# Adaptive-norm transformer layer: long convolution, attention, two gated feed-forward blocks

A Trainium2 kernel in Tile, and a series of changes to it. Each change is traced through the code, then its result is given.

The kernel keeps two token streams, 512 and 256 columns wide, in SBUF and runs a modulated feed-forward, a DFT-based convolution beside attention, and a second feed-forward. Python generators are advanced word by word from `START` and `SCHEDULE`, so modulation, normalization and matrix work are interleaved in the traced code. Float32 operands are split into a high and a low part, and `mm3` adds three TensorE products in PSUM; the first feed-forward forms most gate and up products from seven block products. Large SBUF tiles are cut into blocks by `Arena` and `Ring`, while PSUM tiles rotate over two slots of tag "two" and four of tag "one". Tile derives the semaphore waits for these tiles from the order in which the code reads and writes them.

## The inputs

The reference program's inputs, by name, type and shape:

~~~text
x: float32 [1, 512, 1024]
c: float32 [1, 1024]
ctx: float32 [1, 256, 1024]
c_ctx: float32 [1024]
ada_w: float32 [1, 1024, 9216]
ada_b: float32 [1, 9216]
norm_g: float32 [1, 3, 1024]
ffn_w_gate: float32 [1, 2, 1024, 2816]
ffn_w_up: float32 [1, 2, 1024, 2816]
ffn_w_down: float32 [1, 2, 2816, 1024]
w_in: float32 [1, 1024, 3072]
w_out: float32 [1, 1024, 1024]
hyena_conv_w: float32 [1, 3, 1536]
hyena_conv_b: float32 [1, 1536]
filt_w1: float32 [1, 33, 64]
filt_b1: float32 [1, 64]
filt_w_inner: float32 [1, 2, 64, 64]
filt_b_inner: float32 [1, 2, 64]
filt_sin_freq: float32 [1, 64]
filt_w_out: float32 [1, 64, 1024]
hyena_bias: float32 [1, 512]
diff_lambda: float32 [1, 4, 64]
diff_subln_g: float32 [1, 128]
final_g: float32 [1024]
~~~

## The kernel

This version passes the check below. Parts that the changes do not touch are left out, as marked.

~~~python
import math
import numpy as np
import concourse.bass as bass
import concourse.tile as tile
from concourse import mybir
from concourse.masks import make_identity
from concourse._compat import with_exitstack
from contextlib import ExitStack
F32 = mybir.dt.float32
F32R = mybir.dt.float32r
AF = mybir.ActivationFunctionType
ALU = mybir.AluOpType
AX = mybir.AxisListType
PSUM = bass.MemoryType.PSUM
P = 128
D = 1024
KT = D // P
TL = 512
TC = 256
TT = TL + TC
FF = 2816
NFT = FF // P
GROUPS = (5, 6, 7, 4)
GROUPS1 = (4, 2, 4, 4, 4, 4)
PACE = {"p": 0.2, 2: 0.35, 4: 1.6}
HT = TT // 2
ADA = range(2, 8)
N_FIRST = 2
DH = 512
HC = 256
NL = 512
HEADS = 4
EPS = 1e-6
SUB_EPS = 1e-5
LAM_INIT = 0.8 - 0.6 * math.exp(0.0)
ARENA_R, ARENA_R2, ARENA_F = 28672, 8192, 18496
GAP = 64
R2_AT = ARENA_R + GAP
U_AT, A_AT = 6144, 18432
SMALL, ZONE_F = 2049, 7008
START = """
x P P A P x Apv Av Av M P R0g Av Apv R0v M R0v Agpv Bg x R0v R1 Agpv B Ev M Bg B Ap R1g R1 Bv f0 R0 f0 M Av R0
# ... lines 43 to 45 left out
SIDE = (4, 2)
SCHEDULE = """
# ... lines 48 to 55 left out
PC = {}
# ... lines 57 to 63 left out
NPC = _n
class Arena:
    def __init__(self, ap, words, zone=0):
        self.parts, self.clock = [(0, words, ap)], 0
        self.words, self.zone = words, zone
        self.free = [(0, words - zone, 0)] + ([(words - zone, words, 0)] if zone else [])
        self.low = words
    def extend(self, ap, at, words):
        self.parts.append((at, at + words, ap))
        self.free = sorted(self.free + [(at, at + words, 0)])
    def view(self, a, b):
        for s, e, ap in self.parts:
            if s <= a and b <= e:
                return ap[:, a - s:b - s]
        raise MemoryError("block across parts")
    def get(self, words, at=None):
        words = (words + 7) // 8 * 8
        small = words < SMALL and self.zone > 0
        best = None
        segs = self.free
        runs = []
        for s, e, t in segs:
            if runs and runs[-1][-1][1] == s:
                runs[-1].append((s, e, t))
            else:
                runs.append([(s, e, t)])
        for run in runs:
            lo, hi = run[0][0], run[-1][1]
            if hi - lo < words:
                continue
            for start in (lo, hi - words):
                t = max(tt for s, e, tt in run if s < start + words and e > start)
                inside = start >= self.words - self.zone and self.zone > 0
                key = (small != inside, hi - lo != words, t)
                if best is None or key < best[0]:
                    best = (key, start)
        if at is not None:
            cover = sum(max(0, min(e, at + words) - max(s, at)) for s, e, _ in segs)
            best = (None, at) if cover == words else None
        if best is None:
            raise MemoryError(f"arena: no {words} words in {segs}")
        a, b = best[1], best[1] + words
        rest = []
        for s, e, t in segs:
            if e <= a or s >= b:
                rest.append((s, e, t))
                continue
            if s < a:
                rest.append((s, a, t))
            if e > b:
                rest.append((b, e, t))
        self.free = sorted(rest)
        self.low = min(self.low, sum(e - s for s, e, _ in self.free))
        return Block(self, a, b)
    def put(self, *blocks):
        for b in blocks:
            ar = b.arena
            ar.clock += 1
            ar.free = sorted(ar.free + [(b.a, b.b, ar.clock)])
class Block:
    def __init__(self, arena, a, b):
        self.arena, self.a, self.b = arena, a, b
    def v(self, *dims):
        n = math.prod(dims)
        assert n <= self.b - self.a
        ap = self.arena.view(self.a, self.a + n)
        if len(dims) == 1:
            return ap
        names = "abcde"[:len(dims)]
        kw = {x: d for x, d in zip(names[1:], dims[1:])}
        return ap.rearrange(f"p ({' '.join(names)}) -> p {' '.join(names)}", **kw)
class Ring:
    def __init__(self, arena, n, words):
        self.blocks = [arena.get(words) for _ in range(n)]
        self.i = 0
    def next(self):
        self.i += 1
        return self.blocks[(self.i - 1) % len(self.blocks)]
@with_exitstack
def dit_layer(ctx: ExitStack, tc: tile.TileContext, a, out):
    nc = tc.nc
    V, S, G, T = nc.vector, nc.scalar, nc.gpsimd, nc.tensor
    const = ctx.enter_context(tc.tile_pool(name="const", bufs=1))
    dram = ctx.enter_context(tc.tile_pool(name="dram", bufs=1, space=bass.MemoryType.DRAM))
    ps = ctx.enter_context(tc.tile_pool(name="ps", bufs=1, space=PSUM))
    def bank2(name):
        return ps.tile([P, 1024], F32, tag="two", name=name, bufs=2)
    def bank1(name):
        return ps.tile([P, 512], F32, tag="one", name=name, bufs=4)
    prm = const.tile([P, NPC], F32, name="prm")
    nc.sync.dma_start(prm, a["prm"])
    def pc(name, i=0, n=1):
        s = PC[name][0] + i
        return prm[:, s:s + n]
    ident = const.tile([P, P], F32, name="ident")
    make_identity(nc, ident)
    ones_d = const.tile([P, P], F32, name="ones_d")
    V.memset(ones_d, 1.0 / D)
    ones_e = const.tile([P, P], F32, name="ones_e")
    V.memset(ones_e, 1.0 / P)
    eps_t = const.tile([P, 2], F32, name="eps_t")
    V.memset(eps_t[:, 0:1], EPS)
    V.memset(eps_t[:, 1:2], SUB_EPS)
    cs = const.tile([P, KT, 2], F32, name="cs")
    cs4 = const.tile([P, KT, 4], F32R, name="cs4")
    cs0 = const.tile([P, KT, 4], F32, name="cs0")
    V.memset(cs0, 0.0)
    mod = const.tile([P, 2, 9, KT], F32, name="mod")
    gsc = const.tile([P, 2, 3, KT], F32, name="gsc")
    hg = const.tile([P, 2, 2, KT], F32, name="hg")
    A = Arena(const.tile([P, ARENA_F], F32, name="arena_f"), ARENA_F, ZONE_F)
    R = Arena(const.tile([P, ARENA_R], F32R, name="arena_r"), ARENA_R)
    sL_b, sC_b = A.get(KT * TL), A.get(KT * TC)
    sL, sC = sL_b.v(KT, TL), sC_b.v(KT, TC)
    def s_seg(seg):
        t0, n, st = seg
        return sL[:, :, t0:t0 + n] if st == 0 else sC[:, :, t0 - TL:t0 - TL + n]
    r_raw, r_h, r_l = Ring(A, 2, 2048), Ring(R, 3, 1024), Ring(R, 3, 1024)
    aux = {"lo": V, "ew": G}
    def take(parts, word):
        name = word.rstrip("gvp")
        aux["plain"] = "p" in word[len(name):]
        aux["lo"], aux["ew"] = G if "g" in word[len(name):] else V, V if "v" in word[len(name):] else G
        next(parts[name])
        aux["lo"], aux["ew"] = V, G
    def split(hi, lo, src, eng=V):
        S.copy(hi, src)
        eng.tensor_tensor(out=lo, in0=src, in1=hi.bitcast(F32), op=ALU.subtract)
    def stream(src, width=1024):
        raw = r_raw.next()
        nc.sync.dma_start(raw.v(2 * width), src)
        res = []
        for c in range(2):
            h, l = r_h.next().v(width), r_l.next().v(width)
            split(h, l, raw.v(2, width)[:, c, :], aux["lo"])
            res.append((h, l))
        return res
    def mm3(out_, lh, ll, rh, rl, start, stop):
        T.matmul(out_, lh, rh, start=start, stop=False)
        T.matmul(out_, lh, rl, start=False, stop=False)
        T.matmul(out_, ll, rh, start=False, stop=stop)
    def finish_mods(j, st, src):
        s0 = PC["ada_b"][0] + 8 * j
        V.tensor_tensor(out=mod[:, st, j, :], in0=src, in1=prm[:, s0:s0 + 8], op=ALU.add)
        if j % 3 == 1:
            n = j // 3
            V.scalar_tensor_tensor(out=gsc[:, st, n, :], in0=mod[:, st, j, :], scalar=1.0,
                                   in1=pc("g", 8 * n, 8), op0=ALU.add, op1=ALU.mult)
        if j in (2, 8):
            V.tensor_scalar(out=hg[:, st, j // 8, :], in0=mod[:, st, j, :], scalar1=0.5, scalar2=None, op0=ALU.mult)
    def first_mods(ring, slots, rows):
        banks = []
        def products():
            for i in range(KT):
                t = bank1(f"ada_a{i}")
                banks.append(t)
                for c in range(2):
                    h, l = slots[c]
                    w = ring.next().v(1024)
                    nc.sync.dma_start(w, a["ada01"][2 * i + c])
# ... lines 224 to 228 left out
                    for k in range(4):
                        for vec, x in terms:
                            T.matmul(t[0:4, 0:256], vec[:, 4 * c + k, :], x[:, 256 * k:256 * k + 256],
                                     start=c + k == 0 and x is terms[0][1], stop=c + k == 4 and x is terms[-1][1])
                    yield
        def places():
            for i in range(KT):
                t = banks[i]
                row, red_b = rows.next().v(256)[0:4], A.get(8)
                red = red_b.v(2, 4)[:, :, 0:2]
# ... lines 239 to 243 left out
                for j in range(2):
                    V.tensor_scalar(out=mod[:, :, j, i], in0=red[:, j, :], scalar1=pc("ada_b", 8 * j + i),
                                    scalar2=None, op0=ALU.add)
                V.tensor_scalar(out=gsc[:, :, 0, i], in0=mod[:, :, 1, i], scalar1=1.0, scalar2=pc("g", i),
                                op0=ALU.add, op1=ALU.mult)
# ... lines 249 to 251 left out
    def ada_sum(j, st, acc):
        red_b = A.get(KT)
        red = red_b.v(KT)
        for half in range(2):
            pt = bank1(f"ada_ps{j}_{st}{half}")
            for n in range(4):
                T.transpose(pt[:, n * P:(n + 1) * P], acc[:, (4 * half + n) * P:(4 * half + n + 1) * P], ident)
            V.tensor_reduce(out=red[:, 4 * half:4 * half + 4], in_=pt.rearrange("p (n k) -> p n k", k=P),
                            axis=AX.X, op=ALU.add)
        finish_mods(j, st, red)
        A.put(red_b)
    def ada_steps(js):
        ring = Ring(A, 2, D)
        for j in js:
            streams = (0, 1) if j < 5 else (0,)
            acc_b = [A.get(D) for _ in streams]
            for k in range(KT):
                w = ring.next().v(D)
                nc.sync.dma_start(w, a["ada"][j - 2, :, k, :])
                for st in streams:
                    acc, sc = acc_b[st].v(D), cs[:, k, st:st + 1]
                    if k == 0:
                        V.tensor_scalar(out=acc, in0=w, scalar1=sc, scalar2=None, op0=ALU.mult)
                    else:
                        V.scalar_tensor_tensor(out=acc, in0=w, scalar=sc, in1=acc, op0=ALU.mult, op1=ALU.add)
                    yield
            for st in streams:
                ada_sum(j, st, acc_b[st].v(D))
                A.put(acc_b[st])
                yield
        A.put(*ring.blocks)
    def rinv_of(mean_ps, eps_col, n, tmp=A):
        rb, tb = tmp.get(n), tmp.get(n)
        r, t = rb.v(n), tb.v(n)
        e = eps_t[:, eps_col:eps_col + 1]
        S.activation(r, mean_ps, AF.Abs_reciprocal_sqrt, bias=e)
        V.scalar_tensor_tensor(out=t, in0=mean_ps, scalar=e, in1=r, op0=ALU.add, op1=ALU.mult)
        V.scalar_tensor_tensor(out=t, in0=t, scalar=-0.5, in1=r, op0=ALU.mult, op1=ALU.mult)
        V.scalar_tensor_tensor(out=r, in0=t, scalar=1.5, in1=r, op0=ALU.add, op1=ALU.mult)
        tmp.put(tb)
        return rb
    def rms_sum(seg, n_add=KT, tmp=A, eng=V):
        s, n = s_seg(seg), seg[1]
        acc_b, sq = tmp.get(n), [tmp.get(n) for _ in range(2)]
        S.activation(acc_b.v(n), s[:, 0, :], AF.Square)
        for k in range(1, KT):
            S.activation(sq[k % 2].v(n), s[:, k, :], AF.Square)
            if k < n_add:
                eng.tensor_tensor(out=acc_b.v(n), in0=acc_b.v(n), in1=sq[k % 2].v(n), op=ALU.add)
        return [acc_b] + (sq if n_add == KT else [sq[(KT - 1) % 2], sq[KT % 2]]), n_add
    def rms_rinv(seg, name, blocks, n_add, tmp=A):
        n = seg[1]
        m = bank1(f"ms_{name}")[:, :n]
        left = KT - n_add
        for i, b in enumerate(blocks[:1 + left]):
            T.matmul(m, ones_d, b.v(n), start=i == 0, stop=i == left)
        A.put(*blocks)
        return rinv_of(m, 0, n, tmp)
    def modulate(seg, nidx, uh, ul, k, y, rb):
# ... lines 311 to 320 left out
    def adaln(seg, nidx, u, name):
        n = seg[1]
        sums = rms_sum(seg)
        yield
        rb = rms_rinv(seg, name, *sums)
        yield
        ys = Ring(A, 3, n)
        for k in range(KT):
            y = ys.next().v(n)
            modulate(seg, nidx, *u(), k, y, rb)
            if k == KT - 1:
                A.put(rb, *ys.blocks)
            if k % 2:
                yield
    MAGIC = 12582912.0
# ... lines 336 to 338 left out
    PI_LO = 3.1415925
    kspec_d = dram.tile([2, 2, P, 4, HC], F32, name="kspec_d")
    def dft_fwd(fw, xs, ft, t):
        for par in range(2):
            fh, fl = [w.rearrange("p (m t f) -> p m t f", m=2, t=2) for w in fw[par]]
            for trig in range(2):
                o = t[par][:, trig * HC:(trig + 1) * HC]
                for m in range(2):
                    xh, xl = xs(par, trig, m)
                    mm3(o, fh[:, m, trig, ft * P:(ft + 1) * P], fl[:, m, trig, ft * P:(ft + 1) * P], xh, xl,
                        m == 0, m == 1)
        return t
    def combine(t, lo, hi):
        eb = A.get(2 * HC)
        e = eb.v(2 * HC)
        S.copy(e, t[0])
        V.tensor_tensor(out=lo, in0=t[1], in1=e, op=ALU.add)
        V.tensor_tensor(out=hi, in0=e, in1=t[1], op=ALU.subtract)
        A.put(eb)
# ... lines 358 to 425 left out
    def ffn(idx, n_tok, segs, tail_segs, u_b, uh, ul, places, wd_at, side, before_last, first):
        act_b = Ring(A, 2, n_tok)
        f0 = 0
        for g, nf in enumerate(GROUPS):
            last = g == len(GROUPS) - 1
            ah_b, al_b = [R.get(nf * n_tok, x) for x in places(g, nf)]
            ah, al = ah_b.v(nf, n_tok), al_b.v(nf, n_tok)
            for fi in range(nf):
# ... lines 434 to 453 left out
                side(f0 + fi)
            if last:
                A.put(*act_b.blocks)
            def down(i, wh, wl, d, seg):
                t0, n, st = seg
                t = bank1(f"dn{idx}{g}{i}{d}")[:, :n]
                for f in range(nf):
                    mm3(t, wh[:, f, :], wl[:, f, :], ah[:, f, t0:t0 + n], al[:, f, t0:t0 + n], f == 0, f == nf - 1)
                dst = s_seg(seg)[:, d, :]
                V.scalar_tensor_tensor(out=dst, in0=t, scalar=hg[:, st, idx, d:d + 1], in1=dst,
                                       op0=ALU.mult, op1=ALU.add)
            wsrc = [a["wd"][(f0 * P * D + dp * nf * P * 256):(f0 * P * D + (dp + 1) * nf * P * 256)]
                    .rearrange("(p x) -> p x", p=P) for dp in range(4)]
            if not last:
                for dp in range(4):
                    wgt = stream(wsrc[dp], nf * P)
# ... lines 470 to 475 left out
            else:
# ... lines 477 to 483 left out
                after = before_last()
                for i, seg in enumerate(tail_segs):
                    for d in range(KT):
                        if i and d == 0:
                            yield
                        down(i, wdh[:, d // 2, d % 2], wdl[:, d // 2, d % 2], d, seg)
                        if i == len(tail_segs) - 1 and d == KT - 1:
                            A.put(ah_b, al_b, *wd_b)
                        if i:
                            yield
                    after(i)
            f0 += nf
    def macaron1(u_b, uh, ul, pre, act_b, side, steps):
        NP0 = GROUPS1[0]
        x_b = [R.get(1024, A_AT + 12 * 2 * HT), R.get(1024, R2_AT + 6144), R.get(1024, R2_AT + 7168)]
        slots = [(b.v(2, 512)[:, 0, :], b.v(2, 512)[:, 1, :])
                 for b in x_b + r_h.blocks[::-1] + r_l.blocks[::-1]]
        NS = len(slots)
        ab = R.get(2 * 4 * TT, R2_AT)
        acts = {}
        def act_views(nf):
            return [ab.v(2, 4, TT)[:, i, 0:nf, :] for i in range(2)]
        acts[0] = act_views(NP0)
        ah, al = acts[0]
        for f in range(NP0):
            if f == 0:
                pg, pu = [t[:, :TT] for t in pre]
            else:
                wgt = stream(a["wgu0"][f])
                pg, pu = bank2(f"g0{f}")[:, :TT], bank2(f"u0{f}")[:, :TT]
                for m, pp in enumerate((pg, pu)):
                    wh, wl = [w.rearrange("p (k f) -> p k f", k=KT) for w in wgt[m]]
# ... lines 516 to 523 left out
            side(f)
        t_b = [[R.get(4 * HT, A_AT + (2 * i + j) * 4 * HT) for j in range(2)] for i in range(3)]
        def blk(kh, th):
            return [w[:, 4 * kh:4 * kh + 4, HT * th:HT * th + HT] for w in (uh, ul)]
        b11, b12, b21, b22 = blk(0, 0), blk(0, 1), blk(1, 0), blk(1, 1)
        t1, t2, t3 = [[b.v(4, HT) for b in x] for x in t_b]
        t4 = b12
        def token_sums():
            z_ = A.get(2 * HT)
            x, y, z = [b.v(2, HT) for b in act_b.blocks + [z_]]
            def sub(eng, o, p, q, op=ALU.subtract):
                p, q = [w.bitcast(F32) if w.dtype == F32R else w for w in (p, q)]
                eng.tensor_tensor(out=o, in0=p, in1=q, op=op)
            for q in range(2):
                c = slice(2 * q, 2 * q + 2)
                p11, p12, p21, p22 = [[w[:, c, :] for w in b] for b in (b11, b12, b21, b22)]
                sub(G, z, p12[1], p11[1])
                sub(V, x, p12[0], p11[0])
                sub(G, y, p22[0], p12[0])
                sub(V, x, x, z, ALU.add)
                split(t1[0][:, c, :], t1[1][:, c, :], x)
                yield
                sub(G, z, p22[1], p12[1])
                sub(V, x, p22[0], x)
                sub(V, x, x, p22[1], ALU.add)
                split(t2[0][:, c, :], t2[1][:, c, :], x)
                yield
                sub(V, y, y, z, ALU.add)
                split(t3[0][:, c, :], t3[1][:, c, :], y)
                if q:
                    A.put(z_)
                yield
                sub(V, x, p21[0], x)
                sub(V, x, x, p21[1], ALU.add)
                split(t4[0][:, c, :], t4[1][:, c, :], x)
                yield
        units, order = [], []
        f0, done = 0, 0
        for g, nf in enumerate(GROUPS1):
            last = g == len(GROUPS1) - 1
            if g:
                for pr in range(nf // 2):
                    for m in range(2):
                        units.append(a["wgu1"][(f0 - NP0) // 2 + pr, m])
                        order += [("p", (g, pr, m, j), len(units) - 1) for j in range(7)]
            n_d = min(KT, 2048 // (nf * P))
            for d in range(KT):
# ... lines 571 to 576 left out
        def load(u):
            if u < len(units):
                raws[u] = r_raw.next()
                nc.sync.dma_start(raws[u].v(2048)[:, :units[u].shape[1]], units[u])
        s_r = [A.get(512) for _ in range(2)]
        sv = [b.v(512) for b in s_r]
        def source(i):
            kind, arg, u = order[i]
            if kind == "d":
                g, nf, d, dd = arg
                return raws[u].v(2048)[:, dd * nf * P:(dd + 1) * nf * P], []
            a11, a12, a21, a22 = [raws[u].v(4, 512)[:, k, :] for k in range(4)]
            j = arg[3]
            src = (a11, sv[1], a21, sv[0], a12, a22, sv[1])[j]
            sums = {1: [(sv[0], a21, a22, ALU.add), (sv[1], sv[0], a11, ALU.subtract)],
                    2: [(a21, a11, a21, ALU.subtract)], 6: [(sv[1], a12, sv[1], ALU.subtract)]}.get(j, [])
            return src, sums
        def sums_of(i):
            if i < len(order):
                for o, p, q, op in source(i)[1]:
                    V.tensor_tensor(out=o, in0=p, in1=q, op=op)
        def cast(i):
            u = order[i][2]
            if i == 0 or order[i - 1][2] != u:
                load(u + 1)
            src = source(i)[0]
            S.copy(slots[i % NS][0][:, :src.shape[1]], src)
        def low(i):
            src = source(i)[0]
            h, l = [w[:, :src.shape[1]] for w in slots[i % NS]]
            V.tensor_tensor(out=l, in0=src, in1=h.bitcast(F32), op=ALU.subtract)
        st = {}
        def product(g, pr, m, j, slot):
            if j == 0:
                st["ab"], st["cd"] = bank2(f"ab{g}{pr}{m}"), bank2(f"cd{g}{pr}{m}")
            at = (0, 1, 2, 3, 0, 2, 3)[j]
            o = st["cd" if at > 1 else "ab"][:, 512 * (at % 2):512 * (at % 2) + HT]
            bh, bl = (b11, t2, t3, t1, b21, t4, b22)[j]
            wh, wl = [w.rearrange("p (k f) -> p k f", k=4) for w in slot]
            for k in range(4):
                terms = ((wh, bh), (wh, bl), (wl, bh))
                for n, (w, b) in enumerate(terms):
                    T.matmul(o, w[:, k, :], b[:, k, :], start=j < 4 and k + n == 0, stop=k == 3 and n == 2,
                             skip_group_check=True)
        def after_product(g, pr, m, j, banks):
            pa, pb, pc_, pd = [banks[i // 2][:, 512 * (i % 2):512 * (i % 2) + HT] for i in range(4)]
            act = [b.v(2, HT) for b in act_b.blocks]
            ah, al = acts[g]
            def out(i, t, src=None):
                o = act[i][:, t, :]
                if m == 0:
                    S.activation(o, o if src is None else src, AF.Silu)
                else:
                    V.tensor_tensor(out=o, in0=src, in1=o, op=ALU.mult)
            def add(i, t, p, q):
                if m == 0:
                    V.tensor_tensor(out=act[i][:, t, :], in0=p, in1=q, op=ALU.add)
                    out(i, t)
                else:
                    w = st["w_r"].next().v(HT)
                    V.tensor_tensor(out=w, in0=p, in1=q, op=ALU.add)
                    out(i, t, w)
            if "u_r" not in st:
                st["u_r"], st["w_r"] = Ring(A, 2, HT), Ring(A, 2, HT)
            u_r, w_r = st["u_r"], st["w_r"]
            if j == 0:
                st["u"] = u_r.next().v(HT)
                S.copy(st["u"], pa)
            elif j == 1:
                V.tensor_tensor(out=st["u"], in0=pb, in1=st["u"], op=ALU.add)
            elif j == 2:
                st["w"] = act[1][:, 1, :] if m == 0 else w_r.next().v(HT)
                V.tensor_tensor(out=st["w"], in0=pc_, in1=st["u"], op=ALU.add)
            elif j == 3:
                V.tensor_tensor(out=st["w"], in0=pd, in1=st["w"], op=ALU.add)
                out(1, 1, st["w"])
            elif j == 4:
                out(0, 0, pa)
            elif j == 5:
                add(1, 0, pc_, st["u"])
                if m:
                    split(ah[:, 2 * pr + 1, :], al[:, 2 * pr + 1, :], act_b.blocks[1].v(TT))
            else:
                add(0, 1, pd, st["u"])
                if m:
                    split(ah[:, 2 * pr, :], al[:, 2 * pr, :], act_b.blocks[0].v(TT))
        def down(g, nf, d, slot, seg):
            t0, n, strm = seg
            t = bank1(f"dn0{g}{d}{strm}")[:, :n]
            ah, al = acts[g]
            wh, wl = [w[:, :nf * P].rearrange("p (f d) -> p f d", f=nf) for w in slot]
            fs = [f for i in range(nf // 2) for f in (2 * i + 1, 2 * i)] if g else range(nf)
            for f in fs:
                mm3(t, wh[:, f, :], wl[:, f, :], ah[:, f, t0:t0 + n], al[:, f, t0:t0 + n], f == fs[0], f == fs[-1])
            return t
        def after_down(t, d, seg):
            dst = s_seg(seg)[:, d, :]
            V.scalar_tensor_tensor(out=dst, in0=t, scalar=hg[:, seg[2], 0, d:d + 1], in1=dst, op0=ALU.mult, op1=ALU.add)
        LA = NS - 1
        load(0)
        for i in range(LA):
            sums_of(i)
            cast(i)
            low(i)
        sums, paced = token_sums(), [0.0]
        pending, n = None, len(order)
        def pace(share):
            paced[0] += share
            while paced[0] >= 1:
                paced[0] -= 1
                next(steps, None)
        for i, (kind, arg, u) in enumerate(order):
            last = kind == "d" and arg[0] == len(GROUPS1) - 1
            slot = slots[i % NS]
            if kind == "p":
                if arg[3] == 0:
                    acts[arg[0]] = act_views(GROUPS1[arg[0]])
                product(*arg, slot)
                post = lambda arg=arg, banks=(st["ab"], st["cd"]): after_product(*arg, banks)
            else:
                g, nf, d, _ = arg
                if pending and d == 0:
                    pending()
                    pending = None
                ts = [(down(g, nf, d, slot, seg), d, seg) for seg in ((SEG_L,) if last else (SEG_L, SEG_C))]
                post = lambda ts=ts: [after_down(*x) for x in ts]
            ahead = i + LA
            if ahead < n:
                cast(ahead)
                sums_of(ahead + 1)
            if pending:
                pending()
            if ahead < n:
                low(ahead)
            pending = post
            if kind == "d" and arg[0] == 0:
                next(sums, None)
            elif not last:
                pace(PACE["p" if kind == "p" else arg[1]])
        pending()
        for _ in steps:
            raise ValueError("modulations left")
        assert next(sums, 0) == 0
        A.put(*st["u_r"].blocks, *st["w_r"].blocks, *s_r, *act_b.blocks)
        R.put(*u_b, *[b for x in t_b for b in x])
        yield
        for i in range(n - KT, n):
            g, nf, d, _ = order[i][1]
            after_down(down(g, nf, d, slots[i % NS], SEG_C), d, SEG_C)
            if d == KT - 1:
                R.put(ab, *x_b)
            yield
    SEG_L, SEG_C = (0, TL, 0), (TL, TC, 1)
    SEG_A, SEG_B = (0, TL // 2, 0), (TL // 2, TL // 2, 0)
    S.activation(cs.rearrange("p k s -> p s k"), pc("c", 0, 16).rearrange("p (s k) -> p s k", s=2), AF.Silu)
    split(cs4[:, :, 0:2], cs4[:, :, 2:4], cs)
    S.copy(cs0[:, :, 0:2], cs)
    u_b = [R.get(KT * TT, U_AT + i * KT * TT) for i in range(2)]
# ... lines 735 to 737 left out
    with tc.tile_pool(name="early", bufs=1) as early:
        E = Arena(early.tile([P, ARENA_R2], F32, name="arena_e"), ARENA_R2)
        ada_ring, rows = Ring(E, 3, 1024), Ring(E, 1, 256)
        spare = r_raw.blocks[1]
        ada_ring.blocks += [Block(A, spare.a + i * 1024, spare.a + (i + 1) * 1024) for i in range(2)]
        y_r = [Ring(E, 2, TL), Ring(E, 2, TC)]
        slots = [(r_h.blocks[2].v(1024), r_l.blocks[2].v(1024)), [b.v(KT * TT)[:, KT * TT - 1024:] for b in u_b]]
        first = {}
        def load_x():
            for i in range(2):
                nc.sync.dma_start(sL[:, 4 * i:4 * i + 4, :], a["xT"][:, 4 * i:4 * i + 4, :])
                yield
            nc.sync.dma_start(sC, a["ctxT"])
            yield
        def first_norm(i):
            seg = (SEG_L, SEG_C)[i]
            sums = rms_sum(seg, tmp=E, eng=aux["ew"])
            yield
            rb = rms_rinv(seg, f"a{i}", *sums, tmp=E)
            yield
            for k in range(KT):
                y = y_r[i].next().v(seg[1])
                modulate(seg, 0, uh, ul, k, y, rb)
                yield
        def first_weights():
            first["w"] = [[w.rearrange("p (k f) -> p k f", k=KT) for w in x] for x in stream(a["wgu0"][0])]
            yield
        def first_tile(i):
            t0, n, _ = (SEG_L, SEG_C)[i]
            for k in range(KT):
                for m in range(2):
                    if m not in first:
                        first[m] = bank2(f"gu0{m}")
                    wh, wl = first["w"][m]
                    mm3(first[m][:, t0:t0 + n], wh[:, k, :], wl[:, k, :], uh[:, k, t0:t0 + n], ul[:, k, t0:t0 + n],
                        k == 0, k == KT - 1)
                yield
        prods, places = first_mods(ada_ring, slots, rows)
        parts = {"x": load_x(), "A": prods, "M": places, "P": filter_mlp(), "R0": first_norm(0), "R1": first_norm(1),
                 "E": first_weights(), "f0": first_tile(0), "f1": first_tile(1), "B": spec}
        for word in START.split():
            take(parts, word)
        for name, g in parts.items():
            assert name == "B" or next(g, 0) == 0, name
    R.extend(ctx.enter_context(tc.tile_pool(name="late", bufs=1)).tile([P, ARENA_R2], F32R, name="arena_r2"),
             R2_AT, ARENA_R2)
    steps = ada_steps(ADA)
    def side(f):
        for _ in range(SIDE[f] if f < len(SIDE) else 0):
            next(spec)
        if f == len(SIDE) - 1:
            assert next(spec, 0) == 0
        for _ in range((2, 6, 6, 4)[f]):
            next(steps)
    rest = macaron1(u_b, uh, ul, [first[m] for m in range(2)], act_b, side, steps)
    next(rest)
    u_b = [R.get(KT * TT, U_AT + i * KT * TT) for i in range(2)]
    uh, ul = u_b[0].v(KT, TT), u_b[1].v(KT, TT)
    def proj(pp, h, l, t0, n):
        h, l = [w.rearrange("p (k f) -> p k f", k=KT) for w in (h, l)]
        for k in range(KT):
            mm3(pp, h[:, k, :], l[:, k, :], uh[:, k, t0:t0 + n], ul[:, k, t0:t0 + n], k == 0, k == KT - 1)
    yhy_d = dram.tile([4, P, TL], F32, name="yhy_d")
    def hy_tile(i, wgt, dst):
        t = bank1(f"hy_ps{i}")
        proj(t, wgt[0], wgt[1], 0, TL)
        w0 = PC["conv_w"][0]
        S.activation(dst, t, AF.Identity, scale=prm[:, w0 + 12 + i:w0 + 13 + i], bias=pc("conv_b", i))
        V.scalar_tensor_tensor(out=dst[:, 1:], in0=t[:, :TL - 1], scalar=prm[:, w0 + i:w0 + i + 1],
                               in1=dst[:, 1:], op0=ALU.mult, op1=ALU.add)
        V.scalar_tensor_tensor(out=dst[:, :TL - 1], in0=t[:, 1:], scalar=prm[:, w0 + 24 + i:w0 + 25 + i],
                               in1=dst[:, :TL - 1], op0=ALU.mult, op1=ALU.add)
    dft_b = {}
    def dft_load():
        for n, at in (("e", A_AT), ("o", A_AT + 4096), ("t", A_AT + 6144)):
            dft_b[n] = [R.get(1024, at), R.get(1024, at + 1024)]
        raw = r_raw.next()
# ... lines 815 to 823 left out
    def hy_in(half):
# ... lines 825 to 827 left out
        for c2 in range(2):
            ct = 2 * half + c2
            x_b = [A.get(TL) for _ in range(2)]
            wgt = stream(a["win"][ct])
            for i in range(2):
                hy_tile(4 * (i + 1) + ct, wgt[i], x_b[i].v(TL))
            V.tensor_tensor(out=uc[:, c2].rearrange("p e m -> p m e"),
                            in0=x_b[0].v(TL // 2, 2), in1=x_b[1].v(TL // 2, 2), op=ALU.mult)
            A.put(*x_b)
            yield
    def hy_fwd(half):
        h = hy[half]
        uc = h["u"].v(2, 2, TL // 2)
        ut_b = [R.get(4 * HC, A_AT + 2048 + i * 4 * HC) for i in range(2)]
        uth, utl = [b.v(4, HC) for b in ut_b]
        for e in range(2):
# ... lines 844 to 851 left out
        for ft in range(2):
            fw = [[b.v(1024) for b in dft_b[n]] for n in "eo"]
            t = bank2(f"dft_u{half}{ft}")
            h["t"].append(dft_fwd(fw, lambda par, trig, m: (uth[:, 2 * par + m, :], utl[:, 2 * par + m, :]),
                                  ft, [t[:, 0:512], t[:, 512:1024]]))
            if ft:
# ... lines 858 to 884 left out
    def hy_x0(half):
        wgt = stream(a["win"][4 + half])
        hy[half]["x"] = []
        for c2 in range(2):
            x0_b = A.get(TL)
            hy_tile(2 * half + c2, wgt[c2], x0_b.v(TL))
            hy[half]["x"].append(x0_b)
            yield
# ... lines 893 to 924 left out
    STK_AT = (A_AT, A_AT + 4096, A_AT, U_AT + 8192)
    def rotated(t, x):
        rope = late["rope"].v(2, TL)
        raw_b, sw_b = A.get(TL), A.get(TL)
        raw, sw = raw_b.v(TL), sw_b.v(TL)
        S.copy(raw, t)
        V.tensor_tensor(out=x, in0=t, in1=rope[:, 0, :], op=ALU.mult)
        V.stream_shuffle(sw, raw, mask)
        aux["ew"].tensor_tensor(out=sw, in0=sw, in1=rope[:, 1, :], op=ALU.mult)
        V.tensor_tensor(out=x, in0=x, in1=sw, op=ALU.add)
        A.put(raw_b, sw_b)
# ... lines 936 to 1075 left out
    def wo_evac(t, d, seg):
        dst = s_seg(seg)[:, d, :]
        V.scalar_tensor_tensor(out=dst, in0=t, scalar=mod[:, 0, 5, d:d + 1], in1=dst, op0=ALU.mult, op1=ALU.add)
    def yhy_load():
        late["yhy"] = [R.get(4 * TL, A_AT + 4096 + i * 4 * TL) for i in range(2)]
        yhy_h, yhy_l = [b.v(4, TL) for b in late["yhy"]]
        for c in range(2):
            raw = r_raw.next()
            for ct in range(2):
                nc.sync.dma_start(raw.v(4, TL)[:, ct, :], yhy_d[2 * c + ct])
            split(yhy_h[:, 2 * c:2 * c + 2, :], yhy_l[:, 2 * c:2 * c + 2, :], raw.v(4, TL)[:, 0:2, :], aux["lo"])
        late["users"] = 2
        yield
    def wo(group, half):
# ... lines 1090 to 1094 left out
        for rw in range(2):
            res = stream(a["wout"][group, rw])
            for c, wgt in enumerate(res):
                wh, wl = [w.rearrange("p (d k f) -> p d k f", d=2, k=4) for w in wgt]
                for d2 in range(2):
# ... lines 1100 to 1103 left out
                    wo_evac(t, d, seg)
                    if d == KT - 1 and group:
                        A.put(*yat[half])
                    elif d == KT - 1:
                        late["users"] -= 1
                        if not late["users"]:
                            A.put(*late["yhy"])
                    yield
    def norm2(half):
        if not half:
            late["u"] = [R.get(KT * TL, U_AT + i * KT * TL) for i in range(2)]
        yield from adaln((SEG_A, SEG_B)[half], 2, lambda: [b.v(KT, TL) for b in late["u"]], f"c{half}")
    def first_tiles():
        late["act"] = A.get(N_FIRST * TL)
# ... lines 1118 to 1132 left out
    def norm_c():
        for i, _ in enumerate(adaln(SEG_C, 1, lambda: (uh, ul), "b1")):
            if i == 5:
                A.put(sC_b)
            yield
    parts = {"Z": rest, "G": adaln(SEG_L, 1, lambda: (uh, ul), "b0"), "D": dft_load(), "C": norm_c(), "L": lam_prep(), "J": yhy_load(), "F": first_tiles()}
    for i in range(2):
        parts.update({f"I{i}": hy_in(i), f"T{i}": hy_fwd(i), f"S{i}": hy_spec(i), f"X{i}": hy_x0(i),
                      f"Y{i}": hy_out(i), f"V{i}": values(i), f"H{i}": wo(0, i), f"W{i}": wo(1, i), f"N{i}": norm2(i)})
    for h in range(HEADS):
        parts.update({f"Q{h}": qk(h), f"K{h}": stack_qk(h)})
        for q in range(4):
            parts.update({f"s{h}{q}": scores(h, q), f"w{h}{q}": weights(h, q)})
        for i in range(2):
            parts.update({f"a{h}{i}": attend(h, i), f"n{h}{i}": head_norm(h, i)})
    words = SCHEDULE.split()
    last_u, last_q, last_w, last_a = (max(i for i, w in enumerate(words) if w[0] in ws) for ws in ("IXQV", "Q", "w", "a"))
    for i, word in enumerate(words):
        take(parts, word)
        if i == last_u:
            A.put(*u_b)
        if i == last_q:
            A.put(late["rope"])
        if i == last_w:
            A.put(*late["p"][1].blocks, *late["z"].blocks, late["lam"])
        if i == last_a:
            A.put(*late["p"][0].blocks, *late["a"])
    for name, g in parts.items():
        if name != "F":
            assert next(g, 0) == 0, name
    u_b = late["u"]
    uh, ul = u_b[0].v(KT, TL), u_b[1].v(KT, TL)
    steps = ada_steps(range(8, 9))
    def before1():
        def after(i):
            seg = (SEG_A, SEG_B)[i]
            n = seg[1]
            s = s_seg(seg)
            sums = rms_sum(seg, KT - i)
            yb = A.get(KT * n)
            y = yb.v(KT, n)
            for k in range(KT):
                if k % 4 == 1:
                    S.activation(y[:, k, :], s[:, k, :], AF.Copy, scale=pc("fg", k))
            rb = rms_rinv(seg, f"f{i}", *sums)
            for k in range(KT):
                if k % 4 == 1:
                    G.tensor_tensor(out=y[:, k, :], in0=y[:, k, :], in1=rb.v(n), op=ALU.mult)
                else:
                    V.scalar_tensor_tensor(out=y[:, k, :], in0=s[:, k, :], scalar=pc("fg", k), in1=rb.v(n),
                                           op0=ALU.mult, op1=ALU.mult)
                if k % 4 == 3:
                    nc.sync.dma_start(out[i, k // 4], y[:, k - 3:k + 1, :])
            A.put(rb, yb)
        return after
    for _ in ffn(1, TL, [SEG_L], [SEG_A, SEG_B], u_b, uh, ul,
                 lambda g, nf: (A_AT, A_AT + nf * TL), R2_AT, lambda f: [next(steps, None) for _ in range(4)], before1, parts["F"]):
        pass
def _cols(v):
    return np.ascontiguousarray(np.asarray(v, np.float32).reshape(-1, P).T)
def _shape_constants():
    f32 = np.float32
    perm = np.concatenate([np.arange(0, NL, 2), np.arange(1, NL, 2)])
    t = np.linspace(0.0, 1.0, NL, dtype=f32)[:, None]
    omega = (f32(2.0 * math.pi / NL) * np.arange(NL, dtype=f32))[:, None]
    bands = np.linspace(1e-4, 15, 16, dtype=f32)[None, :]
    ang = (omega * bands).astype(f32)
    emb = np.concatenate([t, np.cos(ang.astype(np.float64)), -np.sin(ang.astype(np.float64))], axis=-1).astype(f32)
    embT = np.zeros((P, NL // 2), f32)
    embT[:33], embT[64:97] = np.split(emb[perm].T, 2, axis=1)
    deltas = np.abs(np.linspace(math.log(1e-2) / 1.5, math.log(1e-2) / 0.3, DH, dtype=f32))
    decay = np.exp((-t * deltas).astype(np.float64)).astype(f32)
# ... lines 1205 to 1214 left out
    cols = np.tile(np.arange(64), TL // 64).astype(f32)
# ... lines 1216 to 1225 left out
def _layout(i):
    f = {k: np.asarray(v) for k, v in i.items()}
    prm = np.zeros((P, NPC), np.float32)
    def put(name, v):
        prm[:v.shape[0], PC[name][0]:PC[name][1]] = v
# ... lines 1231 to 1239 left out
    put("fb", np.tile(np.concatenate([f["filt_b1"][0][:, None], f["filt_b_inner"][0].T], axis=1), (2, 1)))
    put("freq", np.tile(f["filt_sin_freq"][0][:, None], (2, 1)))
# ... lines 1242 to 1253 left out
    for name, wd, groups in (("wd1", f["ffn_w_down"][0, 0], GROUPS1), ("wd", f["ffn_w_down"][0, 1], GROUPS)):
        parts, f0 = [], 0
        for nf in groups:
            n_d = 2 if name == "wd" else min(KT, 2048 // (nf * P))
            x = wd[f0 * P:(f0 + nf) * P].reshape(nf, P, KT // n_d, n_d, P).transpose(2, 1, 3, 0, 4)
            parts.append(x.reshape(-1))
            f0 += nf
        w[name] = np.concatenate(parts)
# ... lines 1262 to 1273 left out
def kernel(**inputs):
# ... lines 1275 to 1278 left out
    for name, x in _layout(inputs).items():
        arrays[f"in_{name}"] = x
        args[name] = nc.dram_tensor(f"in_{name}", x.shape, F32, kind="ExternalInput").ap()
    o = nc.dram_tensor("out_T", (2, 2, P, 4, 256), F32, kind="ExternalOutput").ap()
# ... lines 1283 to 1288 left out
~~~

## The check

Each version is built for the chip and then run in the instruction-level simulator with its race detector on. The run must end, and the outputs must be finite and agree with the reference within bounds. A version can fail by a data race (a PSUM bank conflict among them), a semaphore race, a deadlock, NaN or inf, wrong values, a read of memory that it has not written, or a refusal by the build. The simulator fills memory that was never written with NaN and refuses most reads of bytes that still belong to an earlier tile. Tile gives a tile its slot at its first write; tiles of one tag take their slots in the order in which the code first writes them, while other ready work may be reordered; a deadlock over slots is found when the kernel is built.

## Change 1, to the kernel above

~~~diff
--- before.py
+++ after.py
@@ -1162,7 +1162,6 @@
             assert next(g, 0) == 0, name
     u_b = late["u"]
     uh, ul = u_b[0].v(KT, TL), u_b[1].v(KT, TL)
-    steps = ada_steps(range(8, 9))
     def before1():
         def after(i):
             seg = (SEG_A, SEG_B)[i]
@@ -1186,7 +1185,7 @@
             A.put(rb, yb)
         return after
     for _ in ffn(1, TL, [SEG_L], [SEG_A, SEG_B], u_b, uh, ul,
-                 lambda g, nf: (A_AT, A_AT + nf * TL), R2_AT, lambda f: [next(steps, None) for _ in range(4)], before1, parts["F"]):
+                 lambda g, nf: (A_AT, A_AT + nf * TL), R2_AT, lambda f: None, before1, parts["F"]):
         pass
 def _cols(v):
     return np.ascontiguousarray(np.asarray(v, np.float32).reshape(-1, P).T)
~~~

This removes the late `ada_steps(range(8, 9))` generator and passes the second `ffn` a side function that does nothing, leaving `ADA` as printed. Two things are to be checked: whether `hg[:, 0, 1, :]` is still written by a `finish_mods` call with j = 8 before `down` in `ffn` reads it, and whether every `A.get` in `ffn` and `before1` still finds room in the arena's altered free list.

`finish_mods` stores halved gates with `out=hg[:, st, j // 8, :]` under `if j in (2, 8)`, so j = 2 fills index 0 and j = 8 fills index 1. `ada_sum` calls it once per j and stream, for the j that `ada_steps(js)` is given. `ADA = range(2, 8)` ends at 7. The deleted `ada_steps(range(8, 9))` supplied j = 8, for stream 0, and with it the write of `hg[:, 0, 1, :]`.

The second `ffn` is called with idx 1, and its segments have st = 0. Its `down` passes `scalar=hg[:, st, idx, d:d + 1]`, which is `hg[:, 0, 1, d]`. The j = 8 write that preceded this read is gone, so the gate column is read as memory never filled.

The deleted generator took `Ring(A, 2, D)`, one `acc_b` and one `red_b`: 2048 + 1024 + 8 words. With nine yields and four calls per f, it had returned them all at f = 4, before `before_last()`. The diff adds no request to `A`. The unwritten gate stops the version.

Verdict: it reads memory that it has not written, or goes out of bounds.

Result: the version read memory that it had not written, or went out of bounds.

~~~text
RuntimeError: Attempt to read data for sbuf tensor hg_83 (id: 16) accessed memory that's uninitialized
~~~

## Change 2, to the kernel above

~~~diff
--- before.py
+++ after.py
@@ -22,9 +22,8 @@
 NFT = FF // P
 GROUPS = (5, 6, 7, 4)
 GROUPS1 = (4, 2, 4, 4, 4, 4)
-PACE = {"p": 0.2, 2: 0.35, 4: 1.6}
 HT = TT // 2
-ADA = range(2, 8)
+ADA = range(2, 9)
 N_FIRST = 2
 DH = 512
 HC = 256
@@ -274,11 +273,12 @@
                         V.tensor_scalar(out=acc, in0=w, scalar1=sc, scalar2=None, op0=ALU.mult)
                     else:
                         V.scalar_tensor_tensor(out=acc, in0=w, scalar=sc, in1=acc, op0=ALU.mult, op1=ALU.add)
+                if k % 2:
                     yield
             for st in streams:
                 ada_sum(j, st, acc_b[st].v(D))
-                A.put(acc_b[st])
-                yield
+            A.put(*acc_b)
+            yield
         A.put(*ring.blocks)
     def rinv_of(mean_ps, eps_col, n, tmp=A):
         rb, tb = tmp.get(n), tmp.get(n)
@@ -496,8 +496,7 @@
     def macaron1(u_b, uh, ul, pre, act_b, side, steps):
         NP0 = GROUPS1[0]
         x_b = [R.get(1024, A_AT + 12 * 2 * HT), R.get(1024, R2_AT + 6144), R.get(1024, R2_AT + 7168)]
-        slots = [(b.v(2, 512)[:, 0, :], b.v(2, 512)[:, 1, :])
-                 for b in x_b + r_h.blocks[::-1] + r_l.blocks[::-1]]
+        slots = [(b.v(2, 512)[:, 0, :], b.v(2, 512)[:, 1, :]) for b in r_h.blocks + r_l.blocks + x_b]
         NS = len(slots)
         ab = R.get(2 * 4 * TT, R2_AT)
         acts = {}
@@ -618,8 +617,9 @@
                 for n, (w, b) in enumerate(terms):
                     T.matmul(o, w[:, k, :], b[:, k, :], start=j < 4 and k + n == 0, stop=k == 3 and n == 2,
                              skip_group_check=True)
-        def after_product(g, pr, m, j, banks):
-            pa, pb, pc_, pd = [banks[i // 2][:, 512 * (i % 2):512 * (i % 2) + HT] for i in range(4)]
+        def after_product(g, pr, m, j):
+            pa, pb = [st["ab"][:, 512 * i:512 * i + HT] for i in range(2)]
+            pc_, pd = [st["cd"][:, 512 * i:512 * i + HT] for i in range(2)]
             act = [b.v(2, HT) for b in act_b.blocks]
             ah, al = acts[g]
             def out(i, t, src=None):
@@ -665,7 +665,7 @@
             t = bank1(f"dn0{g}{d}{strm}")[:, :n]
             ah, al = acts[g]
             wh, wl = [w[:, :nf * P].rearrange("p (f d) -> p f d", f=nf) for w in slot]
-            fs = [f for i in range(nf // 2) for f in (2 * i + 1, 2 * i)] if g else range(nf)
+            fs = [f for i in range(nf // 2) for f in (2 * i + 1, 2 * i)]
             for f in fs:
                 mm3(t, wh[:, f, :], wl[:, f, :], ah[:, f, t0:t0 + n], al[:, f, t0:t0 + n], f == fs[0], f == fs[-1])
             return t
@@ -678,13 +678,8 @@
             sums_of(i)
             cast(i)
             low(i)
-        sums, paced = token_sums(), [0.0]
+        sums = token_sums()
         pending, n = None, len(order)
-        def pace(share):
-            paced[0] += share
-            while paced[0] >= 1:
-                paced[0] -= 1
-                next(steps, None)
         for i, (kind, arg, u) in enumerate(order):
             last = kind == "d" and arg[0] == len(GROUPS1) - 1
             slot = slots[i % NS]
@@ -692,12 +687,9 @@
                 if arg[3] == 0:
                     acts[arg[0]] = act_views(GROUPS1[arg[0]])
                 product(*arg, slot)
-                post = lambda arg=arg, banks=(st["ab"], st["cd"]): after_product(*arg, banks)
+                post = lambda arg=arg: after_product(*arg)
             else:
                 g, nf, d, _ = arg
-                if pending and d == 0:
-                    pending()
-                    pending = None
                 ts = [(down(g, nf, d, slot, seg), d, seg) for seg in ((SEG_L,) if last else (SEG_L, SEG_C))]
                 post = lambda ts=ts: [after_down(*x) for x in ts]
             ahead = i + LA
@@ -711,12 +703,10 @@
             pending = post
             if kind == "d" and arg[0] == 0:
                 next(sums, None)
-            elif not last:
-                pace(PACE["p" if kind == "p" else arg[1]])
+            elif kind == "d" and not last:
+                next(steps, None)
         pending()
-        for _ in steps:
-            raise ValueError("modulations left")
-        assert next(sums, 0) == 0
+        assert next(sums, 0) == 0 and next(steps, 0) == 0
         A.put(*st["u_r"].blocks, *st["w_r"].blocks, *s_r, *act_b.blocks)
         R.put(*u_b, *[b for x in t_b for b in x])
         yield
@@ -787,7 +777,8 @@
             next(spec)
         if f == len(SIDE) - 1:
             assert next(spec, 0) == 0
-        for _ in range((2, 6, 6, 4)[f]):
+        if f:
+            next(steps)
             next(steps)
     rest = macaron1(u_b, uh, ul, [first[m] for m in range(2)], act_b, side, steps)
     next(rest)
@@ -1162,7 +1153,6 @@
             assert next(g, 0) == 0, name
     u_b = late["u"]
     uh, ul = u_b[0].v(KT, TL), u_b[1].v(KT, TL)
-    steps = ada_steps(range(8, 9))
     def before1():
         def after(i):
             seg = (SEG_A, SEG_B)[i]
@@ -1186,7 +1176,7 @@
             A.put(rb, yb)
         return after
     for _ in ffn(1, TL, [SEG_L], [SEG_A, SEG_B], u_b, uh, ul,
-                 lambda g, nf: (A_AT, A_AT + nf * TL), R2_AT, lambda f: [next(steps, None) for _ in range(4)], before1, parts["F"]):
+                 lambda g, nf: (A_AT, A_AT + nf * TL), R2_AT, lambda f: None, before1, parts["F"]):
         pass
 def _cols(v):
     return np.ascontiguousarray(np.asarray(v, np.float32).reshape(-1, P).T)
~~~

This moves modulation 8 into `ADA`, replaces pacing with fixed steps, reorders `slots`, and drops the captured `banks` and the flush before a group's first `down`. Two things are to be checked: whether each deferred `after_product` reads the `st["ab"]` and `st["cd"]` tiles its own product filled, and whether every `ah` and `al` slice is written before the group's first `down` reads it.

In the order loop, `product(*arg, slot)` runs first and `pending()`, the previous entry's post, runs later in the same trip. At j = 0 `product` rebinds `st["ab"]` and `st["cd"]` to new `bank2` tiles. The post now looks `st` up when it runs. For j = 0 to 5 the next product keeps the tiles. The post of (1, 0, 0, 6) runs after product (1, 0, 1, 0) has rebound both.

That post executes `add(0, 1, pd, st["u"])`, with `pd` taken from `cd101` instead of `cd100`. Product j = 0 has `at` = 0 and wrote only `ab101`; `cd101` is first written at j = 2. Tag "two" has two slots, so the read falls on bytes still owned by `cd100`.

The second place is also broken. Group 1's first `down` is now traced before the post of (1, 0, 1, 6), which splits into `ah[:, 0, :]`. `act_views` reuses `ab`, so `down` would multiply group 0's row 0. That comes seven products later, so the `cd101` read is met first.

Verdict: it reads memory that it has not written, or goes out of bounds.

Result: the version read memory that it had not written, or went out of bounds.

~~~text
RuntimeError: Attempt to read data for psum tensor cd101_1550 (id: 61) accessed memory that's potentially conflicting with
  - cd100_1437 (line 149, id: 59)
~~~

## Change 3, to the kernel above

~~~diff
--- before.py
+++ after.py
@@ -665,7 +665,7 @@
             t = bank1(f"dn0{g}{d}{strm}")[:, :n]
             ah, al = acts[g]
             wh, wl = [w[:, :nf * P].rearrange("p (f d) -> p f d", f=nf) for w in slot]
-            fs = [f for i in range(nf // 2) for f in (2 * i + 1, 2 * i)] if g else range(nf)
+            fs = [f for i in range(nf // 2) for f in (2 * i + 1, 2 * i)]
             for f in fs:
                 mm3(t, wh[:, f, :], wl[:, f, :], ah[:, f, t0:t0 + n], al[:, f, t0:t0 + n], f == fs[0], f == fs[-1])
             return t
~~~

This makes `down` in `macaron1` take the row blocks of group 0 in the odd-before-even order that the other groups already use. Two things are to be checked: whether `fs` names each f of group 0 exactly once, with start on the first matmul and stop on the last, and whether all four slices of `ah` and `al` of `acts[0]` are written before the first `down` reads them.

For group 0, `GROUPS1[0]` is 4, so i takes 0 and 1 and `fs` becomes [1, 0, 3, 2]. Each f appears once. `mm3` gets start when `f == fs[0]`, which is 1, and puts it on its first matmul; it gets stop when `f == fs[-1]`, which is 2, and puts it on its third. The 12 matmuls go to one `bank1` tile of at most 512 columns, one bank. The first overwrites and the other 11 accumulate, as the Trainium skill's PSUM page describes for a group opened by one flagged matmul. Only the order of the float32 sum differs.

The `for f in range(NP0)` loop with its `side(f)` calls is complete before the order loop traces any `down`. In the version it starts from, one `down` read `ah` and `al` at f = 0, 1, 2, 3. The permuted list reads the same four slices in the same call, and `down` writes neither operand between its matmuls. Each slice therefore has the same earlier writer, and Tile's wait for it moves with the matmul.

Verdict: it passes the check.

Result: the version passed the check.

## Change 4, to the kernel above

~~~diff
--- before.py
+++ after.py
@@ -274,6 +274,7 @@
                         V.tensor_scalar(out=acc, in0=w, scalar1=sc, scalar2=None, op0=ALU.mult)
                     else:
                         V.scalar_tensor_tensor(out=acc, in0=w, scalar=sc, in1=acc, op0=ALU.mult, op1=ALU.add)
+                if k % 2:
                     yield
             for st in streams:
                 ada_sum(j, st, acc_b[st].v(D))
~~~

This makes the accumulation loop of `ada_steps` yield once per two k rows instead of once per row and stream. Two things are to be checked: whether the generator still has a yield for each of the 18 bare `next(steps)` calls in `side`, and whether the `acc_b` and `red_b` blocks of modulations now reached inside `side` fit in `A` beside the blocks then held.

A modulation with j < 5 now yields four times for its rows, at k = 1, 3, 5, 7, and twice after its sums: six. For j = 5, 6, 7 it yields 4 + 1 = 5. Over `ADA` that is 18 + 15 = 33. `side` makes 2 + 6 + 6 + 4 = 18 bare calls, which end exactly with j = 4, so none meets an exhausted generator. The j = 2 gate is written at calls 5 and 6, before the first `down`. The other 15 yields and the ending need 16 paced calls; the shares sum to 66.4.

Call 1 takes the ring and both `acc_b` as before. The blocks of j = 2 go back at calls 5 and 6 and those of j = 3 are taken at call 7, all inside `side(1)`; calls 11, 12 and 13 lie inside `side(2)`. `get` cuts from a run's edge and nothing else is requested between, so the two freed 1024-word holes leave room for the next pair. A `red_b` is 8 words, returned within its call. After call 18 both versions hold the ring alone, and from j = 5 `streams` is `(0,)`, one block instead of two.

Verdict: it passes the check.

Result: the version passed the check.
